# A change to a kernel

A Trainium2 kernel in raw Bass. Each change is traced through the code before it is run; then its result is given, and at the end why.

## The inputs

From the reference program:

~~~python
D_MODEL = 1024
BATCH = 1
SEQ = 512
DEPTH = 2
DEC_BATCH = 8
DEC_SEQ = 1
PAST_LEN = 1024
PAGE_SIZE = 128
N_MIXERS = 2
N_NSA_LAYERS = (DEPTH + 1) // 2
N_SSM_LAYERS = DEPTH // 2
N_HEADS = 16
HEAD_DIM = 64
N_KV_HEADS = 4
GROUP = N_HEADS // N_KV_HEADS
CMP_BLOCK = 32
CMP_STRIDE = 16
CMP_RATIO = CMP_BLOCK // CMP_STRIDE
SEL_BLOCK = 64
TOP_N = 16
WINDOW = 512
Q_CHUNK = 64
ROPE_THETA = 10000.0
Q_W = N_HEADS * HEAD_DIM
KV_W = N_KV_HEADS * HEAD_DIM
IN_W = Q_W + 6 * KV_W + 3 * N_HEADS
SSM_GROUP = 16
SSM_GROUPS = D_MODEL // SSM_GROUP
SSM_STATE = 64
D_FF = 4 * D_MODEL
EPS = 1e-6
NEG = -1e30
FORCE = 1e9
kernel_name = 'nsa_s5_hybrid_decoder_step'
~~~

The reference program's inputs, by name, type and shape:

~~~text
x_prompt: float32 [1, 512, 1024]
x_sample: float32 [8, 1, 1024]
cache_kv_cmp: float32 [1, 80, 128, 2, 4, 64]
cache_kv_sel: float32 [1, 80, 128, 2, 4, 64]
cache_kv_win: float32 [1, 8, 512, 2, 4, 64]
state_ssm: float32 [1, 8, 2, 64, 64]
page_table: int32 [8, 8]
norm_g: float32 [2, 4, 1024]
mlp_w1: float32 [2, 1024, 4096]
mlp_w2: float32 [2, 4096, 1024]
nsa_w_in: float32 [1, 1024, 2608]
nsa_w_o: float32 [1, 1024, 1024]
nsa_cmp_w1: float32 [1, 2, 2048, 64]
nsa_cmp_w2: float32 [1, 2, 64, 64]
nsa_cmp_pe: float32 [1, 2, 32, 64]
s5_a_re: float32 [1, 64, 64]
s5_a_im: float32 [1, 64, 64]
s5_log_dt: float32 [1, 64]
s5_b_re: float32 [1, 64, 64, 16]
s5_b_im: float32 [1, 64, 64, 16]
s5_c_re: float32 [1, 64, 16, 64]
s5_c_im: float32 [1, 64, 16, 64]
s5_d: float32 [1, 1024]
s5_w_glu: float32 [1, 1024, 1024]
s5_b_glu: float32 [1, 1024]
~~~

## The kernel

This version passes the check below. Parts that the changes do not touch are left out, as marked.

~~~python
from contextlib import ExitStack, contextmanager
import numpy as np
import concourse.bass as bass
from concourse import mybir
F32 = mybir.dt.float32
I32 = mybir.dt.int32
ACT = mybir.ActivationFunctionType
ALU = mybir.AluOpType
AX = mybir.AxisListType
P = 128
D = 1024
SEQ = 512
# ... lines 13 to 16 left out
QT = SEQ // P
DFF = 4 * D
KF = DFF // P
NH, HD, NKV, GRP = 16, 64, 4, 4
# ... lines 21 to 25 left out
WIN = 512
# ... lines 27 to 35 left out
BIG = 1e30
G, CH, NS = 64, 16, 64
# ... lines 38 to 40 left out
def constants():
    half = HD // 2
# ... lines 43 to 46 left out
    rows = np.zeros((P, QT + 1, 2, half), np.float32)
# ... lines 48 to 56 left out
    causal = np.where(np.arange(SEQ)[None, :] - (SEQ - P) > q[:, None], BIG, 0.0).astype(np.float32)
# ... lines 58 to 76 left out
        self.nc, self.ctx, self.dram, self.sems = nc, ctx, dram, []
        self.psum = ctx.enter_context(nc.psum_tensor("psum", [P, 8, 512], F32))
    def buf(self, name, shape, dt=F32, ctx=None):
        return (ctx or self.ctx).enter_context(self.nc.sbuf_tensor(name, shape, dt))
    def place(self, name, shape, offset, dt=F32):
        return self.nc.alloc_sbuf_tensor_at(name, shape, dt, offset=self.base + offset)
    def sem(self, name):
        self.sems.append(self.nc.alloc_semaphore(name=name))
        return self.sems[-1]
# ... lines 86 to 94 left out
NG = 512
# ... lines 96 to 101 left out
def stage_out_mlp(c, layer, w_mix, x, y, places, first, tables):
    nc, ps = c.nc, c.psum
# ... lines 104 to 124 left out
    squared, added, summed, rooted, recip, scaled, joined, h_squared, h_added = (
# ... lines 126 to 134 left out
        at = (layer * 4 + which) * KD + k
# ... lines 136 to 159 left out
        at = q % 2 * P
        return w[(3 + q // 2) % 2], at, NG // 2 + at
    def down_slot(d):
        at = d % 2 * (NG // 2)
# ... lines 164 to 177 left out
    with nc.Block() as block:
        @block.sync
        def _(sp):
            stored = 0
            for j in range(1, 2 + GROUPS_U):
# ... lines 183 to 191 left out
                for n in range(2 * j - 4, 2 * j - 2) if j >= 2 else ():
                    b, half = divmod(n, 2)
                    rows = slice(0, WIN // 2) if half == 0 else slice(WIN // 2, WIN - 1)
# ... lines 195 to 500 left out
        def _(dve):
            ve = nc.vector
            def add(r, n, h):
# ... lines 504 to 703 left out
def stage_glu_mlp(c, layer, w_mix, x, y, places, first, bias):
    nc, ps = c.nc, c.psum
# ... lines 706 to 723 left out
    squared, added, summed, rooted, recip, scaled, joined = (
# ... lines 725 to 729 left out
    y_turned, act_kept, dve_kept, y_written = (c.sem(f"{name}_y_{s}") for s in ("turned", "kept_act", "kept_dve", "written"))
# ... lines 731 to 733 left out
        at = (layer * 4 + which) * KD + k
# ... lines 735 to 741 left out
    sums = c.place(f"{name}_w_sums", [P, 2, 4, KC, P], places["sums"])
# ... lines 743 to 753 left out
        at = q % 2 * P
        return w[(3 + q // 2) % 2], at, NG // 2 + at
    def down_slot(d):
        at = d % 2 * (NG // 2)
# ... lines 758 to 761 left out
    with nc.Block() as block:
        @block.sync
        def _(sp):
# ... lines 765 to 786 left out
            for kk in range(2):
                half = slice(kk * NG, (kk + 1) * NG)
                for t in (2, 3, 4):
# ... lines 790 to 795 left out
                    dst = c.dram["y_prompt"][0, t * P:(t + 1) * P, half] if t < QT else c.dram["y_sample"][:, 0, half]
# ... lines 797 to 1064 left out
        def _(dve):
            ve = nc.vector
            def add(r, n, h):
# ... lines 1068 to 1248 left out
def stage_project(c):
    nc, ps = c.nc, c.psum
# ... lines 1251 to 1254 left out
    turned, h_kept, x_kept, preset = c.sem("x_turned"), c.sem("h_kept"), c.sem("x_kept"), c.sem("x_preset")
# ... lines 1256 to 1273 left out
    with ExitStack() as mine:
# ... lines 1275 to 1291 left out
        with nc.Block() as block:
            @block.sync
            def _(sp):
# ... lines 1295 to 1325 left out
                for i, b in enumerate(ORDER_KV):
                    for t in range(QT + 1):
                        sp.wait_ge(roped, 8 + i * (QT + 1) + t + 1)
                        if t < QT:
                            dst = c.dram[f"{names[b]}_prompt"][0, 0, t * P:(t + 1) * P].rearrange("t s h d -> t (s h d)")
                        elif b < 2:
                            dst = c.dram[f"{names[b]}_sample"][0, :, 0].rearrange("t s h d -> t (s h d)")
                        else:
                            dst = c.dram["kv_win_sample"][0, :, WIN - 1].rearrange("t s h d -> t (s h d)")
# ... lines 1335 to 1444 left out
            def _(act):
                act.wait_ge(preset, 2)
                for i in range(2 * (QT + 1)):
# ... lines 1448 to 1452 left out
                    if kk == 1:
                        if t >= 1:
                            act.wait_ge(squared, t)
                        nc.scalar.activation(junk[0:n], xr[0:n, t, :], ACT.Square, accum_out=stat[0:n, 0, t:t + 1]).then_inc(squared, 1)
                act.wait_ge(squared, QT + 1)
                nc.scalar.activation(stat[:, 1, 0:QT], stat[:, 0, 0:QT], ACT.Sqrt, scale=1.0 / D, bias=c.eps[:]).then_inc(rooted, 1)
                nc.scalar.activation(stat[0:NB, 1, QT:], stat[0:NB, 0, QT:], ACT.Sqrt, scale=1.0 / D, bias=c.eps[0:NB]).then_inc(rooted, 1)
                act.wait_ge(spread, 1)
                nc.scalar.mul(rs[:, 0:SEQ], ps[:, 7, :], -SCALE * D)
                nc.scalar.mul(rs[:, SEQ:T], ps[:, 6, 0:NB], -SCALE * D).then_inc(rs_kept, 1)
                step = nq
                act.wait_ge(inverse, 4)
                for i, b in enumerate(ORDER_KV):
                    for t in range(QT + 1):
                        n = rows_of(t)
                        if t == 1:
# ... lines 1469 to 1471 left out
                            nc.scalar.copy(parts, ps[:, 7, :]).then_inc(parts_kept, 1)
                        act.wait_ge(filled, step + 1)
                        nc.scalar.mul(c.kv[0:n, t, b, :], ps[0:n, step % 6, :], rs_tok[0:n, 0, t:t + 1]).then_inc(freed, 1)
# ... lines 1475 to 1481 left out
            def _(dve):
# ... lines 1483 to 1492 left out
                nc.vector.tensor_reduce(sel[:], c.ident[:].rearrange("p (q b) -> p b q", q=4)[:, 32 - NB:], AX.X, ALU.add).then_inc(sel_made, 1)
                dve.wait_ge(g_kept, 1)
                for i in range(2 * (QT + 1)):
                    t, kk = i // 2, i % 2
                    n = rows_of(t)
                    dve.wait_ge(turned, i + 1)
# ... lines 1499 to 1502 left out
                for rows, ts in ((slice(0, P), slice(0, QT)), (slice(0, NB), slice(QT, QT + 1))):
                    nc.vector.reciprocal(rs_tok[rows, 0, ts], stat[rows, 1, ts]).then_inc(inverse, 1)
                dve.wait_ge(inverse, 2)
                for rows, ts in ((slice(0, P), slice(0, QT)), (slice(0, NB), slice(QT, QT + 1))):
                    nc.vector.tensor_scalar(rs_tok[rows, 1, ts], rs_tok[rows, 0, ts], -1.0, None, ALU.mult).then_inc(inverse, 1)
                for t in range(QT + 1):
                    n = rows_of(t)
                    nc.vector.tensor_scalar(diag[0:n, t, 0:n], c.ident[0:n, 0:n], rs_tok[0:n, 0, t:t + 1], None, ALU.mult).then_inc(diag_made, 1)
                def rope_q(m):
# ... lines 1512 to 1519 left out
                    nc.vector.tensor_add(c.qrT[:, m, :], c.qrT[:, m, :], tmp[:]).then_inc(roped, 1)
# ... lines 1521 to 1573 left out
def compress_first_loads(c, sp):
    for kv in range(2):
        w = c.dram["nsa_cmp_w1"][0, kv].rearrange("(r t d) e -> r d t e", r=2, d=HD)
        for r in range(2):
            for copy in range(2):
                sp.dma_start(c.cmp_w1[copy * HD:(copy + 1) * HD, kv, :, r], w[r]).then_inc(c.cmp_w_ready, 16)
# ... lines 1580 to 1584 left out
def stage_compress(c):
    nc, ps = c.nc, c.psum
# ... lines 1587 to 1590 left out
    turned, kept, summed = c.sem("cmp_turned"), [c.sem("cmp_kept_dve"), c.sem("cmp_kept_act")], c.sem("cmp_summed")
# ... lines 1592 to 1596 left out
    with ExitStack() as mine:
        xt = c.buf("cmp_xt", [P, 2, STRIDE, 2 * P], ctx=mine)
        PE0 = 2 * NSUBP
        bias = c.buf("cmp_bias", [P, 2, 2], ctx=mine)
# ... lines 1601 to 1605 left out
        first = [min(n for n, x in enumerate(turns) if x[0] == i) for i in range(steps)] + [len(turns)]
        def wait_kept(eng, n):
            for e in range(2):
                if (n + 1 - e) // 2 > 0:
                    eng.wait_ge(kept[e], (n + 1 - e) // 2)
        def empty(eng, copy, n):
            i, q, hp = turns[n]
            if n == first[i] + n % 2 and i >= 2:
                eng.wait_ge(summed, i - 1)
            eng.wait_ge(turned, n + 1)
            w = 4 * PAGE // STRIDE
            at = hp * shape_of(i)[0] * w + q * w
            copy(xt[:, i % 2, :, at:at + w], ps[:, n % 3, :].rearrange("p (x t) -> p t x", t=STRIDE)).then_inc(kept[n % 2], 1)
        with nc.Block() as block:
# ... lines 1620 to 1631 left out
            def _(pe):
                new_keys_pe(pe)
                pe.wait_ge(w_ready, 16 * 13)
                nc.tensor.transpose(ps[0:HD, 7, 0:4 * STRIDE], pe_rows[:], c.ident[0:4 * STRIDE, 0:4 * STRIDE]).then_inc(pe_turned, 1)
                def tail(i):
# ... lines 1637 to 1642 left out
                    if kv == 0:
                        cols = NKV * nb * nk
                        nc.tensor.matmul(ps[:, 7, 0:cols], w2[:, 0].rearrange("e a f -> e (a f)"), g[:, 0:cols],
                                         start=True, stop=True).then_inc(out_filled, 1)
                    else:
                        for b in range(nb):
                            for h in range(NKV):
                                at = (h * nb + b) * nk
                                mm = nc.tensor.matmul(ps[0:nk, 7, (b * NKV + h) * HD:(b * NKV + h + 1) * HD],
                                                      g[:, at:at + nk], w2[:, 1, 0, :], start=True, stop=True)
                        mm.then_inc(out_filled, 1)
                def turn(n):
                    i, q, hp = turns[n]
                    u, kv = divmod(i, 2)
                    g = (u - 1) * quads + q
                    if u >= 1 and kv == 0 and hp == 0:
# ... lines 1659 to 1661 left out
                    cols = slice(kv * KVW + hp * P, kv * KVW + hp * P + P)
                    for j in range(4):
                        src = quad_slot(c, g)[:, j, cols] if u >= 1 else c.kv[:, j, 0, cols]
                        mm = nc.tensor.transpose(ps[:, n % 3, j * P:(j + 1) * P], src, c.ident[:])
                    mm.then_inc(turned, 1)
                    if u >= 1 and kv == 1 and hp == 1:
                        pe.wait_ge(turned, n + 1)
                        pe.sem_inc(quad_read, 1)
                def product(i, t):
                    nq, nb, per, nk = shape_of(i)
                    cols = 2 * nb * per
                    if t == 0:
                        wait_kept(pe, first[i + 1])
# ... lines 1675 to 1684 left out
                for i in range(steps + 1):
                    done = 0
                    here = range(first[i], first[i + 1]) if i < steps else range(0)
# ... lines 1688 to 1701 left out
            def _(act):
                def finish(i):
                    kv = i % 2
                    nq, nb, per, nk = shape_of(i)
                    cols = NKV * nb * nk
# ... lines 1707 to 1712 left out
                    for z in range(2):
                        bank = ps[HD:P, 3 + i % 2 * 2 + z, 0:2 * nb * per].rearrange("p (a b n) -> p a b n", a=2, b=nb)
                        for b in range(nb):
                            ins = nc.scalar.activation(t[:, z, :, b], bank[:, :, b, 1:1 + nk], ACT.Identity, bias=bias[HD:P, 1, kv:kv + 1])
# ... lines 1717 to 1721 left out
                for i in range(steps):
                    for n in range(first[i], first[i + 1]):
                        if n % 2 == 1:
                            empty(act, nc.scalar.copy, n)
# ... lines 1726 to 1729 left out
            def _(dve):
# ... lines 1731 to 1735 left out
                def keep_bias(kv):
                    dve.wait_ge(summed, kv + 1)
                    bank = ps[:, 3 + 2 * kv, PE0:PE0 + 2]
                    nc.vector.tensor_copy(bias[HD:P, 0, kv:kv + 1], bank[0:HD, 0:1]).then_inc(bias_done, 1)
                    dve.wait_ge(bias_done, kv + 1)
                    nc.vector.tensor_add(bias[HD:P, 1, kv:kv + 1], bank[HD:P, 1:2], bias[HD:P, 0, kv:kv + 1]).then_inc(bias_kept, 1)
                def copy_out(i):
# ... lines 1743 to 1746 left out
                    if kv == 0:
                        v = bank[:, 0:NKV * nb * nk].rearrange("p (h b n) -> p h b n", h=NKV, b=nb)
                        if u == 0:
                            nc.vector.tensor_copy(c.kcp[:], v[:, :, 0, :]).then_inc(out_kept, 1)
                        else:
                            for half in range(2):
                                for a in range(2):
                                    ins = nc.vector.tensor_copy(c.kcs[half * HD:(half + 1) * HD, a, 2 * u - 2:2 * u, :],
                                                                v[half * HD:(half + 1) * HD, 2 * a + half])
# ... lines 1756 to 1761 left out
                def add(i):
                    nq, nb, per, nk = shape_of(i)
                    dve.wait_ge(shifted, i + 1)
                    t = tmp[:, i % 2, 0:NKV * nb * nk].rearrange("p (a z b n) -> p z a b n", z=2, a=2, b=nb)
# ... lines 1766 to 1770 left out
                for i in range(steps):
                    for n in range(first[i], first[i + 1]):
                        if n % 2 == 0:
                            empty(dve, nc.vector.tensor_copy, n)
                    if 1 <= i <= 2:
                        keep_bias(i - 1)
                    if i >= 1:
                        add(i - 1)
                    if i >= 2:
                        copy_out(i - 2)
                add(steps - 1)
                copy_out(steps - 2)
                copy_out(steps - 1)
KP = 32
# ... lines 1785 to 1798 stand in the diff
        kT = c.buf("att_kT", [P, 2, NKV, SEQ], ctx=mine)
        kcz = c.buf("attc_kcz", [P, NKV, 2, KP], ctx=mine)
# ... lines 1801 to 1808 stand in the diff
        sc = old[:, 0:NKV * SEQ].rearrange("p (h x) -> p h x", h=NKV)
        pcT = old[:, NKV * SEQ:2 * NKV * SEQ].rearrange("p (h x) -> p h x", h=NKV)
        def rows_k(h):
# ... lines 1812 to 1817 stand in the diff
            @block.tensor
# ... lines 1819 to 1861 stand in the diff
                    if h >= 1:
                        pe.wait_ge(o_kept, 2 * h)
                    for t in range(QT):
                        mm = nc.tensor.transpose(ps[:, 7, t * P:(t + 1) * P], sc[:, h, t * P:(t + 1) * P], c.ident[:])
                    mm.then_inc(c_turned, 1)
                for n in range(4):
                    kind, a = divmod(n, 2)
                    for t in range(QT):
                        mm = nc.tensor.transpose(ps[:, n, t * P:(t + 1) * P], c.kv[:, t, 1 + kind, a * P:(a + 1) * P], c.ident[:])
                    mm.then_inc(k_turned, 1)
                def scores_c(h):
                    for j in range(GRP // 2):
                        for t in range(QT):
# ... lines 1875 to 1877 left out
                    mm.then_inc(c_scored, 1)
                pe.wait_ge(spread, 2)
                scores_c(0)
                scores_c(1)
                for e in range(2):
                    pe.wait_ge(k_kept[e], 4)
                scores(0)
                scores_c(2)
                for e in range(2):
                    pe.wait_ge(k_kept[e], 8)
                scores(1)
                scores_c(3)
                for n in range(2, NU + LAG_PV):
# ... lines 1891 to 1902 stand in the diff
            @block.vector
            def _(dve):
                def keep_odd(n):
                    hp, kind, i = unit(n)
                    dve.wait_ge(turned[1], n + 1)
# ... lines 1908 to 1914 stand in the diff
                    dve.wait_ge(c_link, 3 * h + 1)
                    nc.vector.tensor_scalar_max(ctot[:, h], ctot[:, h], 1e-20).then_inc(c_link, 1)
                def weight_c(h):
                    dve.wait_ge(c_link, 3 * h + 2)
                    nc.vector.reciprocal(ctot[:, h], ctot[:, h]).then_inc(c_link, 1)
                    dve.wait_ge(c_link, 3 * h + 3)
                    gate = c.gates[:, 0:QT, :].rearrange("p t (h w) -> p t h w", w=3)[:, :, h * GRP:(h + 1) * GRP, 0]
                    tg = ctot[:, h].rearrange("p (t g) -> p t g", t=QT)
                    nc.vector.tensor_mul(tg, tg, gate).then_inc(c_weight, 1)
                def weigh_c(h):
                    dve.wait_ge(c_weight, h + 1)
                    nc.vector.tensor_mul(rows_k(h), rows_k(h), wide(ctot[:, h])).then_inc(c_scaled, 1)
                for n in range(4):
                    kind, a = divmod(n, 2)
                    dve.wait_ge(k_turned, n + 1)
                    for to in range(2):
                        nc.vector.tensor_copy(kT[to * HD:(to + 1) * HD, kind, 2 * a, :], ps[0:HD, n, :]).then_inc(k_kept[0], 1)
                def mask_c(h):
                    dve.wait_ge(c_scored, NKV)
                    for j in range(2):
                        src = ps[:, 4 + h, j * QT * 2 * KP:(j + 1) * QT * 2 * KP].rearrange("p (t w k) -> p t w k", t=QT, w=2)
                        dst = sc[:, h].rearrange("p (t g k) -> p t g k", t=QT, k=KP)[:, :, 2 * j:2 * j + 2]
                        mask = c.cmask[:].rearrange("p (t k) -> p t k", t=QT).unsqueeze(2).to_broadcast([P, QT, 2, KP])
                        nc.vector.tensor_add(dst, src, mask).then_inc(c_masked, 1)
                def least_c(h):
                    dve.wait_ge(c_masked, 2 * h + 2)
                    nc.vector.tensor_reduce(clow[:, h], rows_k(h), AX.X, ALU.min).then_inc(c_least, 1)
                    dve.wait_ge(c_least, 2 * h + 1)
                    nc.vector.tensor_scalar_min(clow[:, h], clow[:, h], BIG / 10).then_inc(c_least, 1)
                def lower_c(h):
                    dve.wait_ge(c_least, 2 * h + 2)
                    nc.vector.tensor_sub(rows_k(h), rows_k(h), wide(clow[:, h])).then_inc(c_subbed, 1)
                for n in range(NU + LAG):
                    if n < NU:
                        hp, kind, i = unit(n)
                        w = (i + 1) * P
                        dve.wait_ge(scored, n + 1)
# ... lines 1952 to 1972 stand in the diff
                    if n == 2:
                        mask_c(2)
                    if n == 3:
# ... lines 1976 to 1990 stand in the diff
                def keep_even(n):
                    hp, kind, i = unit(n)
                    act.wait_ge(turned[0], n + 1)
# ... lines 1994 to 2000 stand in the diff
                    for to in range(2):
                        nc.scalar.copy(kT[to * HD:(to + 1) * HD, kind, 2 * a + 1, :], ps[HD:P, n, :]).then_inc(k_kept[1], 1)
                act.wait_ge(cleared, 2)
                for g in range(GRP):
                    nc.scalar.copy(vcz[32 * g:32 * g + NCP, :, g // 2, g % 2 * HD:(g % 2 + 1) * HD],
                                   c.vcp[0:NCP, :].rearrange("p (h d) -> p h d", h=NKV)).then_inc(v_spread, 1)
                for n in range(NU + LAG_PV + 1):
                    if LAG <= n < NU + LAG:
                        keep_even(n - LAG)
                    if n < NU:
                        hp, kind, i = unit(n)
                        w = (i + 1) * P
# ... lines 2013 to 2037 stand in the diff
                ve.memset(kcz[:], 0.0).then_inc(cleared, 1)
                ve.memset(vcz[:], 0.0).then_inc(cleared, 1)
                pool.wait_ge(cleared, 2)
                for w in range(2):
# ... lines 2042 to 2047 stand in the diff
                sp.wait_ge(c.h_stored, 16)
                cache.first_selected(sp)
                sp.wait_ge(k_turned, 4)
                cache.first_windows(sp)
NKC = PAST // P
NWC = WIN // P
NC_S = NKC + NWC
def sample_query_parts(c):
    nc, ps = c.nc, c.psum
    cleared, put, gates_out, k_turned = c.sem("sq_cleared"), c.sem("sq_put"), c.sem("sq_gates"), c.sem("sq_k_turned")
    k_kept = c.sem("sq_k_kept")
    def pool_part(pool):
        for b in range(NB):
            pool.dma_start(c.gates_s[b * NH:(b + 1) * NH, :],
                           c.gates[b:b + 1, QT, :].rearrange("o (h w) -> o h w", w=3)).then_inc(gates_out, 16)
        nc.gpsimd.memset(c.qz[:], 0.0).then_inc(cleared, 1)
        pool.wait_ge(cleared, 1)
        for which, src in enumerate((c.qT, c.qrT)):
            flat = c.qz[:, which].rearrange("p a b x -> p a (b x)")
            for t in range(KD):
                a, kv2 = t // 4, t // 2 % 2
                for par in range(2):
                    h = 2 * t + par
                    base = flat[kv2 * HD:(kv2 + 1) * HD, a, :]
                    dst = bass.AP(base.tensor, base.offset + h, [list(base.ap[0]), [P + NH, NB]])
                    nc.gpsimd.tensor_copy(dst, src[par * HD:(par + 1) * HD, t, SEQ:T]).then_inc(put, 1)
        pool.wait_ge(gates_out, 16 * NB)
    def pe_part(pe):
        for which in range(2):
            for a in range(2):
                mm = nc.tensor.transpose(ps[:, 6, (which * 2 + a) * NB:(which * 2 + a + 1) * NB],
                                         c.kv[0:NB, QT, 1 + which, a * P:(a + 1) * P], c.ident[0:NB, 0:NB])
# ... lines 2080 to 2086 left out
class SampleCache:
# ... lines 2088 to 2096 left out
        self.more = None
    def dead(self, q):
        row, half = ((0, 0), (0, 1), (1, 0), (2, 0))[q]
        return self.c.kv[:, 0:QT, row, half * KVW:(half + 1) * KVW]
# ... lines 2101 to 2105 left out
        at = 16 * {(0, 1): 0, (1, 2): 1, (1, 0): 2, (1, 1): 3}[j, part] + 4 * q
        return self.more[:, at:at + 4]
    def v_slots(self, b, n):
        region, at = divmod(b * NC_S + 4 * n, 16)
# ... lines 2110 to 2117 left out
        at = b * NPAGE + j
# ... lines 2119 to 2122 left out
    def page(self, value, kv):
        rows = self.sel_pages[bass.ds(value, 1), :, :].rearrange("g t x -> (g t) x")
        return rows[:, kv * KVW:(kv + 1) * KVW]
    def first_selected(self, sp):
        for q in range(4):
            b, dst = 2 * q, self.k_slots(0, 0, q)
            for i in range(4):
                value = self.values[b][i] if b in self.OWN["sp"] else self.table(sp, b, i)
                sp.dma_start(dst[:, i, :], self.page(value, 0)).then_inc(self.k_landed[0][0][0], 16)
# ... lines 2132 to 2136 left out
    def keys(self, eng, j, part, q):
        b, dst = 2 * q + j, self.k_slots(j, part, q)
        if part == 2:
            self.window_keys(eng, j, q, q % 2)
        else:
            for i in range(4):
                eng.dma_start(dst[:, i, :], self.page(self.values[b][part * 4 + i], 0)).then_inc(self.k_landed[j][part][q % 2], 16)
    def rows_values(self, eng, b, turned):
        for n in range(3):
            dst = self.v_slots(b, n)
            if self.v_free(b, n):
                eng.wait_ge(turned, self.v_free(b, n))
            if n == 0:
                eng.dma_start(dst, self.win[b, :, :, KVW:]).then_inc(self.v_landed[b], 16)
            else:
                for i in range(4):
                    eng.dma_start(dst[:, i, :], self.page(self.values[b][4 * n - 4 + i], 1)).then_inc(self.v_landed[b], 16)
def stage_sample_attention(c, cache):
    nc, ps = c.nc, c.psum
# ... lines 2156 to 2159 left out
    turned, kept, scored, s_done = c.sem("sa_turned"), [c.sem("sa_kept_act"), c.sem("sa_kept_dve")], c.sem("sa_scored"), c.sem("sa_scores_done")
    link = c.sem("sa_link")
    low_ready, exped, weighed = ([c.sem(f"sa_{x}_{w}") for w in ("cmp", "win", "sel")] for x in ("low", "exped", "weighed"))
    imp_in, imp_out, o_done, o_kept, o_rows = (c.sem(f"sa_{x}") for x in ("imp_in", "imp_out", "o_done", "o_kept", "o_rows"))
    p_turned, p_kept = ([c.sem(f"sa_p_{x}_{w}") for w in ("cmp", "win", "sel")] for x in ("turned", "kept"))
    with ExitStack() as mine:
        cache.more = c.buf("sa_more", [P, 72, KVW], ctx=mine)
        kT = c.buf("sa_kT", [P, KT, 512], ctx=mine)
# ... lines 2168 to 2170 left out
        s_win = c.buf("sa_s_win", [P, WIN + NB], ctx=mine)
        s_cmp = c.buf("sa_s_cmp", [P, NCS], ctx=mine)
        low = c.buf("sa_low", [P, 3], ctx=mine)
        tot = c.buf("sa_tot", [P, 3], ctx=mine)
        drop = c.buf("sa_drop", [P, 4, NSEL], ctx=mine)
        one = c.buf("sa_one", [P, 4], ctx=mine)
        pc = c.causal[:, 0:2 * P].rearrange("p (i x) -> p i x", i=2)
        pT = kT[:, 0:3, :].rearrange("p q (j x) -> p (q j) x", x=P)
        pn = c.causal[0:NB, 2 * P:4 * P].rearrange("p (i x) -> p i x", i=2)
# ... lines 2180 to 2185 left out
        with nc.Block() as block:
            @block.sync
            def _(sp):
# ... lines 2189 to 2191 left out
                for b in cache.OWN["sp"]:
                    cache.rows_values(sp, b, turned)
                load_first_weights(c, sp)
                sp.wait_ge(turned, 16)
                sp.dma_start(c.hT[:].rearrange("p k t -> p (k t)"), c.scratch_h).then_inc(c.h_back, 16)
            @block.gpsimd
            def _(pool):
# ... lines 2199 to 2201 left out
                for b in cache.OWN["pool"]:
                    cache.rows_values(pool, b, turned)
            @block.tensor
            def _(pe):
# ... lines 2206 to 2222 left out
                def turn(n):
# ... lines 2224 to 2230 left out
                    if n >= 3:
                        pe.wait_ge(kept[(n - 3) % 2], (n - 3) // 2 + 1)
# ... lines 2233 to 2235 left out
                    mm.then_inc(turned, 1)
                def products(g):
                    for e in range(2):
                        pe.wait_ge(kept[e], 2 * (g + 1))
# ... lines 2240 to 2244 left out
                    mm.then_inc(scored, 4)
                for g in range(NSET):
# ... lines 2247 to 2250 left out
                    if g == 3:
                        pe.wait_ge(imp_in, 1)
                        nc.tensor.transpose(ps[0:NCS, 6, 0:P], s_cmp[:], c.ident[:]).then_inc(imp_out, 1)
# ... lines 2254 to 2259 left out
                    if g == 8:
                        pe.wait_ge(weighed[0], 1)
                        nc.tensor.transpose(ps[0:NCS, 6, 2 * P:3 * P], s_cmp[:], c.ident[:]).then_inc(p_turned[0], 1)
# ... lines 2263 to 2270 left out
                pe.wait_ge(weighed[1], 1)
                turn_p(1, s_win, s_win[:, WIN:], 6, 0)
                pe.wait_ge(weighed[2], 1)
# ... lines 2274 to 2304 left out
            def keep(eng, copy, n):
                eng.wait_ge(turned, n + 1)
                if n >= KT:
                    eng.wait_ge(scored, 4 * ((n - KT) // 4 + 1))
                copy(kT[:, n % KT, :], ps[:, 3 + n % 3, :]).then_inc(kept[n % 2], 1)
            @block.scalar
            def _(act):
                def weights(w, s):
                    act.wait_ge(low_ready[w], 1)
                    nc.scalar.activation(s[:], s[:], ACT.Exp, scale=-1.0, bias=low[:, w:w + 1],
                                         accum_out=tot[:, w:w + 1]).then_inc(exped[w], 1)
# ... lines 2316 to 2323 left out
            def _(dve):
# ... lines 2325 to 2330 left out
                def weigh(w, s):
                    gate = c.gates_s[:, (0, 2, 1)[w]:(0, 2, 1)[w] + 1]
                    dve.wait_ge(exped[w], 1)
                    linked(nc.vector.reciprocal(tot[:, w:w + 1], tot[:, w:w + 1]))
                    nc.vector.tensor_scalar(s[:], s[:], tot[:, w:w + 1], gate, ALU.mult, ALU.mult).then_inc(weighed[w], 1)
# ... lines 2336 to 2352 left out
                nc.vector.tensor_reduce(low[:, 0:1], s_cmp[:], AX.X, ALU.min).then_inc(low_ready[0], 1)
                for n in range(1, 4 * NSET, 2):
                    keep(dve, nc.vector.tensor_copy, n)
                    if n == 4 * 2 + 3:
                        dve.wait_ge(exped[0], 1)
                        linked(nc.vector.reciprocal(tot[:, 0:1], tot[:, 0:1]))
                        nc.vector.tensor_scalar(s_cmp[:], s_cmp[:], tot[:, 0:1], None, ALU.mult).then_inc(imp_in, 1)
                    if n == 4 * 4 + 3:
# ... lines 2361 to 2363 left out
                        nc.vector.tensor_scalar(s_cmp[:], s_cmp[:], c.gates_s[:, 0:1], None, ALU.mult).then_inc(weighed[0], 1)
# ... lines 2365 to 2369 left out
                    if n == 4 * 9 + 3:
                        dve.wait_ge(p_turned[0], 1)
                        nc.vector.tensor_copy(pc[0:NCS, 1, :], ps[0:NCS, 6, 2 * P:3 * P]).then_inc(p_kept[0], 1)
                        dve.wait_ge(scored, 4 * 8)
                        linked(nc.vector.tensor_copy(s_win[:, 0:WIN], ps[:, 2, :]))
                        nc.vector.tensor_reduce(low[:, 1:2], s_win[:], AX.X, ALU.min).then_inc(low_ready[1], 1)
                    if n == 4 * 10 + 3:
                        dve.wait_ge(scored, 4 * 10)
                        select(0)
                weigh(1, s_win)
                dve.wait_ge(scored, 4 * 12)
                select(1)
                nc.vector.tensor_reduce(low[:, 2:3], s_sel[:], AX.X, ALU.min).then_inc(low_ready[2], 1)
                dve.wait_ge(p_turned[1], 1)
                nc.vector.tensor_copy(pT[:, NKC:NC_S, :], ps[:, 6, :].rearrange("p (i x) -> p i x", x=P)).then_inc(p_kept[1], 1)
                nc.vector.tensor_copy(pn[:, 1, :], ps[0:NB, 7, 2 * P:3 * P]).then_inc(p_kept[1], 1)
                weigh(2, s_sel)
                for h in range(2):
                    dve.wait_ge(p_turned[2], h + 1)
                    nc.vector.tensor_copy(pT[:, 4 * h:4 * h + 4, :], ps[:, 3 + h, :].rearrange("p (i x) -> p i x", x=P)).then_inc(p_kept[2], 1)
# ... lines 2390 to 2392 left out
                for b in range(NB):
                    dve.wait_ge(v_read, 4 * (b // 4 + 1))
                    rows = slice(32 * (b % 4), 32 * (b % 4) + NH)
# ... lines 2396 to 2414 left out
        c.gates = c.buf("gates", [P, QT + 1, 3 * NH], ctx=outer)
# ... lines 2416 to 2418 left out
        c.oT = c.xT
# ... lines 2420 to 2432 left out
QK = GP // KD
# ... lines 2434 to 2438 left out
    for _ in range(parts - 1):
# ... lines 2440 to 2446 left out
        self.eng, self.sem, self.n = eng, c.sem(name), 0
# ... lines 2448 to 2451 left out
class SsmTables:
    def __init__(self, c):
        nc = c.nc
        self.c, at = c, c.place
# ... lines 2456 to 2489 left out
        self.pw_ready, self.c_turned, self.c_kept = c.sem("sd_powers_ready"), c.sem("sd_c_turned"), c.sem("sd_c_kept")
# ... lines 2491 to 2511 left out
        for dst, src in ((self.drow, dram["s5_d"]), (self.grow, norm)):
# ... lines 2513 to 2540 left out
        at = (L - 1 - t) * CH
# ... lines 2542 to 2550 left out
        c, nc, ps = self.c, self.c.nc, self.c.psum
# ... lines 2552 to 2557 left out
    def pe_tables(self, pe, k):
        c, nc, ps = self.c, self.c.nc, self.c.psum
# ... lines 2560 to 2565 left out
        for q in range(QK):
            for i in range(2):
                for w in range(2):
                    rows = slice(w * NS, (w + 1) * NS)
# ... lines 2570 to 2577 left out
    def act_start(self, act):
        nc, dt = self.c.nc, self.dt
        act.wait_ge(self.dt_loaded, 16)
        for w in range(2):
            half = slice(w * NS, (w + 1) * NS)
# ... lines 2583 to 2588 left out
    def act_c(self, act):
        nc, ps = self.c.nc, self.c.psum
        for i in range(2):
            for b in range(2):
                act.wait_ge(self.c_turned, 2 * i + b + 1)
                for w in range(2):
                    rows = slice(w * NS, (w + 1) * NS)
# ... lines 2596 to 2601 left out
        nc, ps = self.c.nc, self.c.psum
# ... lines 2603 to 2609 left out
        nc, ps = self.c.nc, self.c.psum
# ... lines 2611 to 2622 left out
        c, ve = self.c, self.c.nc.vector
# ... lines 2624 to 2644 left out
        src = z[:, 0]
# ... lines 2646 to 2704 left out
    def pool(self, pool, mix_done, up_done):
        c, ve = self.c, self.c.nc.gpsimd
# ... lines 2707 to 2721 left out
        for w in range(2):
            rows = slice(w * NS, (w + 1) * NS)
# ... lines 2724 to 2768 left out
        for n in range(6):
            w, src, dst = 1 << n, v[n % 2], v[(n + 1) % 2]
            ta, tb = (x[:, 0:GP * w].rearrange("p (q s) -> p q s", s=w) for x in self.tmp)
            x, out = rot[:, :, :, 0:w], rot[:, :, :, w:2 * w]
            def turned(i):
# ... lines 2774 to 2788 left out
class Ssm:
    def __init__(self, c, tables, joined, h_squared, y_scaled, rooted):
        at = c.place
# ... lines 2792 to 2795 left out
        self.scanned, self.turned_back, self.tz_in, self.y_done, self.y_kept = (c.sem(f"ss_{x}") for x in ("scanned", "turned_back", "tz_in", "y_done", "y_kept"))
# ... lines 2797 to 2836 left out
    def pe(self, pe):
        c, nc, ps, ut, z, tz = self.c, self.c.nc, self.c.psum, self.ut, self.z, self.tz
        U = 0
        Z = (2, 4, 2, 6, 4, 2, 6, 6)
        S = (6, 4, 2, 6, 4, 2, 6, 6)
# ... lines 2842 to 2912 left out
        def state_outputs(k):
# ... lines 2914 to 2916 left out
            for q in range(QK):
                for i in range(2):
                    for w in range(2):
                        rows = slice(w * NS, (w + 1) * NS)
# ... lines 2921 to 2997 left out
    def act(self, act):
        c, nc, ps = self.c, self.c.nc, self.c.psum
# ... lines 3000 to 3026 left out
        def keep_states(n):
# ... lines 3028 to 3030 left out
            dst = self.orow[:, 4 * n:4 * n + 4, :] if n < 4 else self.lrow
            nc.scalar.copy(dst, ps[0:GP, 6 + n % 2, 0:(4 if n < 4 else 2) * P].rearrange("p (j x) -> p j x", x=P)).then_inc(self.st_kept, 1)
        rows = self.rt[:].rearrange("p k (q s) -> p (k q) s", q=QK)
# ... lines 3034 to 3074 left out
        c, nc, ps, rot, rs = self.c, self.c.nc, self.c.psum, self.c.rot, self.rs
        t2, xs = self.t2, self.xs
        Z = (2, 4, 2, 6, 4, 2, 6, 6)
        S = (6, 4, 2, 6, 4, 2, 6, 6)
# ... lines 3079 to 3126 left out
        for i, at in enumerate((P - CH, 0)):
# ... lines 3128 to 3149 left out
        ve = nc.gpsimd
# ... lines 3151 to 3188 left out
        c.ident = c.buf("ident", [P, P])
        c.causal = c.buf("causal", [P, SEQ])
# ... lines 3191 to 3233 left out
def kernel(**inputs):
# ... lines 3235 to 3238 left out
    for name, value in [*inputs.items(), *constants().items()]:
        a = np.ascontiguousarray(value)
        arrays[f"in_{name}"] = a
        dram[name] = nc.dram_tensor(f"in_{name}", a.shape, mybir.dt.from_np(a.dtype), kind="ExternalInput").ap()
    for name, shape in OUTPUTS:
        dram[name] = nc.dram_tensor(f"out_{name}", shape, F32, kind="ExternalOutput").ap()
# ... lines 3245 to 3247 left out
~~~

## The check

Each version is built for the chip and then run in the instruction-level simulator with its race detector on. The run must end, and the outputs must be finite and agree with the reference within bounds. A version can fail by a data race, a semaphore race, a deadlock, NaN or inf, wrong values, a read of memory that it has not written, or a refusal by the build. The simulator fills memory that was never written with NaN and refuses most reads of bytes that still belong to an earlier tile.

## Change 1, to the kernel above

~~~diff
--- before.py
+++ after.py
@@ -1785,14 +1785,14 @@
 def stage_prompt_attention(c, cache):
     nc, ps = c.nc, c.psum
     NU = NH // 2 * 2 * QT
-    LAG, LAG_PV = 3, 5
-    PR = 4
+    LAG, LAG_PV = 4, 6
+    PR = 5
     ORDER = (3, 0, 2, 1)
     k_turned, k_kept, spread = c.sem("att_k_turned"), [c.sem("att_k_kept_dve"), c.sem("att_k_kept_act")], c.sem("attc_spread")
     cleared, v_spread = c.sem("attc_cleared"), c.sem("attc_v_spread")
     c_scored, c_masked, c_least, c_subbed, c_exped, c_link, c_weight, c_scaled, c_turned, c_kept = (
         c.sem(f"attc_{x}") for x in ("scored", "masked", "least", "subbed", "exped", "link", "weight", "scaled", "turned", "kept"))
-    scored, lowered, exped, recip, weighed = (c.sem(f"att_{x}") for x in ("scored", "lowered", "exped", "recip", "weighed"))
+    scored, lowered, exped, recip = (c.sem(f"att_{x}") for x in ("scored", "lowered", "exped", "recip"))
     scaled, turned, kept = ([c.sem(f"att_{x}_{par}") for par in ("even", "odd")] for x in ("scaled", "turned", "kept"))
     o_filled, o_kept = c.sem("att_o_filled"), c.sem("att_o_kept")
     with ExitStack() as mine:
@@ -1801,8 +1801,8 @@
         vcz = c.buf("attc_vcz", [P, NKV, 2, P], ctx=mine)
         pr = c.buf("att_p", [P, PR, 2, SEQ], ctx=mine)
         pT = c.buf("att_pT", [P, 2, 2, QT, SEQ], ctx=mine)
-        low = c.buf("att_low", [P, 4, 2], ctx=mine)
-        tot = c.buf("att_tot", [P, 4, 2], ctx=mine)
+        low = c.buf("att_low", [P, PR, 2], ctx=mine)
+        tot = c.buf("att_tot", [P, PR, 2], ctx=mine)
         clow = c.buf("attc_low", [P, NKV, QT * GRP], ctx=mine)
         ctot = c.buf("attc_tot", [P, NKV, QT * GRP], ctx=mine)
         old = c.qT[:].rearrange("p k t -> p (k t)")
@@ -1812,6 +1812,10 @@
             return sc[:, h].rearrange("p (t g k) -> p (t g) k", t=QT, k=KP)
         def wide(x):
             return x.unsqueeze(2).to_broadcast([P, QT * GRP, KP])
+        def score_bank(n, par):
+            return (2 * n + par) % 3
+        def turn_bank(n, par):
+            return 3 + n % 2 * 2 + par
         def unit(n):
             return n // (2 * QT), n // QT % 2, ORDER[n % QT]
         with nc.Block() as block:
@@ -1819,43 +1823,47 @@
             def _(pe):
                 def scores(n):
                     hp, kind, i = unit(n)
-                    if n >= 2:
-                        pe.wait_ge(lowered, 2 * n - 2)
+                    if n >= 1:
+                        pe.wait_ge(lowered, 2 * n - 1)
                     for par in range(2):
                         rows = slice(par * HD, par * HD + HD)
-                        mm = nc.tensor.matmul(ps[:, 2 * (n % 2) + par, 0:(i + 1) * P], c.qrT[rows, hp, i * P:(i + 1) * P],
+                        mm = nc.tensor.matmul(ps[:, score_bank(n, par), 0:(i + 1) * P], c.qrT[rows, hp, i * P:(i + 1) * P],
                                               kT[rows, kind, hp // 2, 0:(i + 1) * P], start=True, stop=True)
                     mm.then_inc(scored, 1)
                 def turn(n):
                     hp, kind, i = unit(n)
                     for par in range(2):
                         pe.wait_ge(scaled[par], n + 1)
-                        if n >= 1:
-                            pe.wait_ge(kept[par], n)
-                        for j in range(i + 1):
-                            mm = nc.tensor.transpose(ps[:, 4 + par, j * P:(j + 1) * P], pr[:, n % PR, par, j * P:(j + 1) * P], c.ident[:])
-                        mm.then_inc(turned[par], 1)
+                        if n >= 2:
+                            pe.wait_ge(kept[par], n - 1)
+                    for j in range(i + 1):
+                        for other in range(2):
+                            for par in range(2):
+                                z = par ^ other
+                                rows, at = slice(z * HD, (z + 1) * HD), j * P + z * HD
+                                mm = nc.tensor.transpose(ps[:, turn_bank(n, par), at:at + HD], pr[rows, n % PR, par, j * P:(j + 1) * P],
+                                                         c.ident[rows, rows])
+                                if j == i and other == 1:
+                                    mm.then_inc(turned[par], 1)
                 def values(n):
                     hp, kind, i = unit(n)
                     h = hp // 2
                     if kind == 0:
-                        if hp >= 2:
-                            pe.wait_ge(o_kept, hp - 1)
-                        if hp % 2 == 1:
+                        if hp >= 1:
+                            pe.wait_ge(o_kept, hp)
+                        if hp % 2 == 0:
                             pe.wait_ge(c_kept, h + 1)
                     for par in range(2):
                         pe.wait_ge(kept[par], n + 1)
                     for j in range(QT):
                         for par in range(2):
-                            mm = nc.tensor.matmul(ps[par * HD:(par + 1) * HD, 6 + hp % 2, j * P:SEQ],
+                            mm = nc.tensor.matmul(ps[par * HD:(par + 1) * HD, 7, j * P:SEQ],
                                                   c.kv[:, j, 1 + kind, KVW + h * HD:KVW + (h + 1) * HD],
                                                   pT[:, kind, par, j, j * P:SEQ], start=(kind == 0 and j == 0), stop=False)
                     if kind == 1:
-                        if hp % 2 == 0:
-                            pe.wait_ge(c_kept, h + 1)
                         if hp == 0:
                             pe.wait_ge(v_spread, GRP)
-                        mm = nc.tensor.matmul(ps[:, 6 + hp % 2, :], vcz[:, h, hp % 2], pcT[:, h, :], start=False, stop=True)
+                        mm = nc.tensor.matmul(ps[:, 7, :], vcz[:, h, hp % 2], pcT[:, h, :], start=False, stop=True)
                     mm.then_inc(o_filled, 1)
                 def turn_c(h):
                     pe.wait_ge(c_scaled, h + 1)
@@ -1891,12 +1899,10 @@
                     if n < NU:
                         scores(n)
                     if n == LAG:
-                        pe.wait_ge(c_masked, 4)
+                        pe.wait_ge(c_masked, 2 * NKV)
                     if LAG <= n < NU + LAG:
                         turn(n - LAG)
-                    if n == QT + 3:
-                        pe.wait_ge(c_masked, 2 * NKV)
-                    if n % (4 * QT) == 2 * QT + 3 and n < NU:
+                    if n % (4 * QT) == 2 * QT and n < NU:
                         turn_c(n // (4 * QT))
                     if n >= LAG_PV and (n - LAG_PV) % QT == QT - 1:
                         values(n - LAG_PV)
@@ -1908,7 +1914,7 @@
                     if n // QT >= 2:
                         dve.wait_ge(o_filled, n // QT - 1)
                     nc.vector.tensor_copy(pT[:, kind, 1, 0:i + 1, i * P:(i + 1) * P],
-                                          ps[:, 5, 0:(i + 1) * P].rearrange("p (j q) -> p j q", q=P)).then_inc(kept[1], 1)
+                                          ps[:, turn_bank(n, 1), 0:(i + 1) * P].rearrange("p (j q) -> p j q", q=P)).then_inc(kept[1], 1)
                 def total_c(h):
                     dve.wait_ge(c_exped, h + 1)
                     nc.vector.tensor_reduce(ctot[:, h], rows_k(h), AX.X, ALU.add).then_inc(c_link, 1)
@@ -1952,21 +1958,14 @@
                         for par in range(2):
                             if n >= PR:
                                 dve.wait_ge(turned[par], n - PR + 1)
-                            nc.vector.tensor_tensor_reduce(pr[:, n % PR, par, 0:w], ps[:, 2 * (n % 2) + par, 0:w], c.causal[:, SEQ - w:SEQ], 1.0,
-                                                           3e38, ALU.add, ALU.min, low[:, n % 4, par:par + 1]).then_inc(lowered, 1)
+                            nc.vector.tensor_tensor_reduce(pr[:, n % PR, par, 0:w], ps[:, score_bank(n, par), 0:w], c.causal[:, SEQ - w:SEQ], 1.0,
+                                                           3e38, ALU.add, ALU.min, low[:, n % PR, par:par + 1]).then_inc(lowered, 1)
                     if n >= LAG:
                         keep_odd(n - LAG)
                     if 1 <= n <= NU:
                         m = n - 1
-                        hp, kind, i = unit(m)
-                        w = (i + 1) * P
                         dve.wait_ge(exped, 2 * m + 2)
-                        nc.vector.reciprocal(tot[:, m % 4], tot[:, m % 4]).then_inc(recip, 1)
-                        dve.wait_ge(recip, m + 1)
-                        gate = c.gates[:, i, :].rearrange("p (h w) -> p h w", w=3)[:, 2 * hp:2 * hp + 2, 1 + kind]
-                        nc.vector.tensor_mul(tot[:, m % 4], tot[:, m % 4], gate).then_inc(weighed, 1)
-                        dve.wait_ge(weighed, m + 1)
-                        nc.vector.tensor_scalar(pr[:, m % PR, 0, 0:w], pr[:, m % PR, 0, 0:w], tot[:, m % 4, 0:1], None, ALU.mult).then_inc(scaled[0], 1)
+                        nc.vector.reciprocal(tot[:, m % PR], tot[:, m % PR]).then_inc(recip, 1)
                     if n == 1:
                         mask_c(0)
                         mask_c(1)
@@ -1976,15 +1975,15 @@
                         mask_c(3)
                     if n < NU:
                         h, r = divmod(n, 4 * QT)
+                        if r == 1:
+                            least_c(h)
+                        if r == 2:
+                            lower_c(h)
                         if r == QT:
-                            least_c(h)
+                            total_c(h)
                         if r == QT + 1:
-                            lower_c(h)
-                        if r == QT + 3:
-                            total_c(h)
-                        if r == 2 * QT:
                             weight_c(h)
-                        if r == 2 * QT + 1:
+                        if r == QT + 2:
                             weigh_c(h)
             @block.scalar
             def _(act):
@@ -1994,7 +1993,7 @@
                     if n // QT >= 2:
                         act.wait_ge(o_filled, n // QT - 1)
                     nc.scalar.copy(pT[:, kind, 0, 0:i + 1, i * P:(i + 1) * P],
-                                   ps[:, 4, 0:(i + 1) * P].rearrange("p (j q) -> p j q", q=P)).then_inc(kept[0], 1)
+                                   ps[:, turn_bank(n, 0), 0:(i + 1) * P].rearrange("p (j q) -> p j q", q=P)).then_inc(kept[0], 1)
                 for n in range(4):
                     kind, a = divmod(n, 2)
                     act.wait_ge(k_kept[0], 2 * (n + 1))
@@ -2013,25 +2012,19 @@
                         for par in range(2):
                             act.wait_ge(lowered, 2 * n + par + 1)
                             nc.scalar.activation(pr[:, n % PR, par, 0:w], pr[:, n % PR, par, 0:w], ACT.Exp, scale=-1.0,
-                                                 bias=low[:, n % 4, par:par + 1], accum_out=tot[:, n % 4, par:par + 1]).then_inc(exped, 1)
-                    if 1 <= n <= NU:
-                        m = n - 1
-                        act.wait_ge(weighed, m + 1)
-                        hp, kind, i = unit(m)
-                        w = (i + 1) * P
-                        nc.scalar.mul(pr[:, m % PR, 1, 0:w], pr[:, m % PR, 1, 0:w], tot[:, m % 4, 1:2]).then_inc(scaled[1], 1)
-                    if n % (4 * QT) == QT + 2 and n < NU:
+                                                 bias=low[:, n % PR, par:par + 1], accum_out=tot[:, n % PR, par:par + 1]).then_inc(exped, 1)
+                    if n % (4 * QT) == QT - 1 and n < NU:
                         h = n // (4 * QT)
                         act.wait_ge(c_subbed, h + 1)
                         nc.scalar.activation(sc[:, h], sc[:, h], ACT.Exp, scale=-1.0).then_inc(c_exped, 1)
-                    if n % (4 * QT) == 2 * QT + 3 and n < NU:
+                    if n % (4 * QT) == 2 * QT and n < NU:
                         h = n // (4 * QT)
                         act.wait_ge(c_turned, h + 1)
                         nc.scalar.copy(pcT[:, h, :], ps[:, 7, :]).then_inc(c_kept, 1)
                     if n >= LAG_PV and (n - LAG_PV) % (2 * QT) == 0 and n > LAG_PV:
                         hp = (n - LAG_PV) // (2 * QT) - 1
                         act.wait_ge(o_filled, 2 * (hp + 1))
-                        nc.scalar.copy(c.oT[:, hp, 0:SEQ], ps[:, 6 + hp % 2, :]).then_inc(o_kept, 1)
+                        nc.scalar.copy(c.oT[:, hp, 0:SEQ], ps[:, 7, :]).then_inc(o_kept, 1)
             @block.gpsimd
             def _(pool):
                 ve = nc.gpsimd
@@ -2042,6 +2035,14 @@
                     rows = slice(w * HD, (w + 1) * HD)
                     ve.tensor_copy(kcz[rows, :, w, 0:NCP], c.kcp[rows]).then_inc(spread, 1)
                 cache.read_table(pool, "pool")
+                for n in range(NU):
+                    hp, kind, i = unit(n)
+                    w = (i + 1) * P
+                    pool.wait_ge(recip, n + 1)
+                    for par in range(2):
+                        gate = (2 * hp + par) * 3 + 1 + kind
+                        ve.tensor_scalar(pr[:, n % PR, par, 0:w], pr[:, n % PR, par, 0:w], tot[:, n % PR, par:par + 1],
+                                         c.gates[:, i, gate:gate + 1], ALU.mult, ALU.mult).then_inc(scaled[par], 1)
             @block.sync
             def _(sp):
                 cache.read_table(sp, "sp")
~~~

### Trace

1. Hunks in order.
 - Constants: `LAG, LAG_PV = 4, 6`, `PR = 5`; semaphore `weighed` goes.
 - `low`, `tot` get PR slots; `pr` grows with PR.
 - New `score_bank` (banks 0-2) and `turn_bank` (banks 3-6).
 - `scores`, `turn`, `values`: new banks and waits; `turn` now makes 64-row transposes; outputs use bank 7 only.
 - Main PE loop: the `c_masked` wait becomes 8 at n=4; `turn_c` moves to n%16==8.
 - DVE: gate product and even scaling go; `least_c`, `lower_c`, `total_c`, `weight_c`, `weigh_c` move to r=1,2,4,5,6.
 - ACT: odd scaling goes; compressed exp at n%16==3, pcT copy at n%16==8, output copy from bank 7.
 - Pool: a new loop scales both heads and increments `scaled`.

2. Score banks. Score s=2n+par uses bank s%3, whose former tenant is s-3. Scores(n) needs 2n-3 and 2n-2 read, so `lowered` must be 2n-1, which is what `pe.wait_ge(lowered, 2 * n - 1)` asks. Scores(1): banks 2 and 0, wait 1. Scores(2): banks 1 and 2, wait 3. Scores(63): banks 0 and 1, wait 125, covering s=123 and 124. Scores(0) follows `k_kept` 4, which frees banks 0 and 1; scores(1) follows `k_kept` 8, which frees 2 and 3. The new wait in scores(1) sits in the preamble; DVE lowers unit 0 after `scored` 1, already issued, so nothing circles.

3. Do turn banks meet the compressed scores in banks 4-7? `mask_c` adds 2 to `c_masked` for each head, so 8 means all four are read. PE waits for 8 at n=4 before turn(0). DVE reaches `mask_c(3)` at n=3, needing `scored` 4, and scores(3) was issued before that wait. Scores(4) needs `lowered` 7, also from DVE trip 3. The removed wait at n==QT+3 is subsumed.

4. Turn bank reuse. Turn(n) uses 3,4 for even n and 5,6 for odd n; the former tenant is n-2. `pe.wait_ge(kept[par], n - 1)` means units 0..n-2 were copied. Turn(2) waits for 1, turn(63) for 62. ACT and DVE read `turn_bank(n, 0)` and `turn_bank(n, 1)`, the same function, in distinct banks.

5. The 64-row transposes. Input `pr[rows, ..., j*P:(j+1)*P]` is [64,128], identity `c.ident[rows, rows]` is [64,64] on the same partitions, output [128,64] at column j*128+z*64: the z half of the transposed block. Both z are covered for each par, so the result equals the former 128-square one.
 Do two row tiles write one bank at once? The Trainium skill's PSUM page says different row tiles writing one bank × quadrant concurrently collide. The sequence is A/row0, B/row64, A/row64, B/row0, then A/row0 again. The two neighbours that change row tile without changing bank never stand together: A/row64 comes behind B/row64 on the same rows, and that one began after A/row0; the next A/row0 comes behind B/row0 on the same rows. The TensorE page gives matmuls starting and ending in program order. So the second writer of A's bank starts streaming only after an intervening equal-length instruction on its own row tile has streamed, and that one started after the first writer. The skill gives no explicit rule for this spacing, so some risk remains.

6. Completion counts. `turned[par]` is incremented at j==i, other==1, once for each par per unit; being that par's last transpose, in-order completion covers the earlier ones.

7. `pr` reuse at depth 5. DVE at n waits `turned[par]` ≥ n-4, so unit n-5 is transposed. First at n=5 with 1; last at n=63 with 59. Unit n-5 transposed implies `scaled`, hence pool done, hence `recip` and the exp done. That also covers `low` n%5 before the DVE rewrite and `tot` n%5 before ACT rewrites it after `lowered`.

8. The pool loop. DVE waits `exped` 2m+2, takes the reciprocal and increments `recip` once; pool waits n+1. The exp output of both heads and `tot` are therefore complete. Operands are all SBUF: `pr`, `tot`, `c.gates`, with two fp32 [P,1] scalars of one dtype. The gate column (2hp+par)*3+1+kind equals the former view's [2hp+par, 1+kind]. Consecutive pool instructions touch different par, so the Q7 core skew warned of on the GPSIMD page has no pair to hit. The removed waits on `weighed` guarded only removed instructions.

9. Bank 7 shared by `turn_c` and outputs. Values run at PE n=9,13,17,21,25,...; turn_c at 8,24,40,56. Turn_c(0) precedes values(3), which waits `c_kept` 1 (ACT n=8). Turn_c(1) at 24 follows values(15) at 21 and waits `o_kept` 2, made by ACT at 14 and 22. Values(19) at 25 has hp=2, waiting `o_kept` 2 and `c_kept` 2. So no transpose falls between a kind 0 and its kind 1 group, and no written bits are cleared mid-sum. For hp=1, values(11) waits `o_kept` 1; pcT for head 0 was already waited for by hp=0. Last: values(63) at n=69, ACT copies hp=7 at n=70 with `o_filled` 16.

10. Compressed chain. Head 0: mask at DVE n=1, `least_c` later in n=1 (`c_masked` 2), lower n=2, ACT exp n=3, total n=4, weight 5, weigh 6, PE turn 8. Head 1: 17, 18, ACT 19, 20, 21, 22, PE 24. Every producer trip is earlier than its consumer trip.

11. Deadlock round trips. In PE trip n, turn(n-4) needs recip n-3 (DVE trip n-3) and copies of units up to n-6 (trips ≤ n-2). DVE and ACT trip n copy unit n-4 after PE trip n, and DVE lowers unit n first, needing only scores(n). pT reuse: keep(8) at trip 12 waits `o_filled` 1 from PE trip 9; keep(24) at trip 28 waits for 5 from trip 25. PE trip 9 needs ACT trip 8, which needs PE trip 8. No cycle. DVE ends at n=67 with keep(63).

12. Space. `pr` grows by 4096 B, `low` and `tot` by 8 B each. The stage's own buffers come to about 75 KB; the sample stage's `sa_more` alone is 73728 B, with `kT` of at least 6144 B and `s_win` besides, so the printed sizes show it larger. The full total cannot be formed because lines are left out.

13. Weighing. No fault was found. The riskiest new access is two row tiles alternating in one turn bank, closed by the `z = par ^ other` interleave; next is bank 7's double use, closed by `o_kept` and `c_kept`. The version is expected to pass.

Verdict before the run: it passes the check (chance of passing: 86 in 100).

### Result

The version failed with a data race.

~~~text
PsumBankConflict: PSUM bank conflict (core 0): PE WRITE(psum) and the earlier PE WRITE(psum) both use PSUM bank 3, partitions 0-31, and nothing orders them: the earlier instruction is PE instruction #1055 and engine PE is only synchronized with PE instructions through #1052. PSUM collision: two Tensor Engine matmuls from different row tiles (stationary operands at SBUF partitions 0 and 64, tiling mode 64x128) write the same PSUM bank quadrant (partitions 0-127 and 0-127) without ordering. The PE array runs different row tiles of one tiling mode concurrently; on trn2 this is NRT error 1004 (PSUM_COLLISION) at 4 or more fp32 columns per matmul and silently wrong sums at 1-2 columns.
Prior Instruction I-3276 :  PE Matmult wait:S[att_scaled_odd]>=1 out=[dt.float32@psum_set+1536:[[4096, 128], [1, 64]]] in=[dt.float32@ident_set:[[128, 64], [1, 64]], dt.float32@att_p_set:[[5120, 64], [1, 128]]] start_tensor_calc=True stop_tensor_calc=True is_transpose=True tile_size=(64, 128) tile_position=(0, 0) 
Current Instruction I-3278 :  PE Matmult out=[dt.float32@psum_set+1600:[[4096, 128], [1, 64]]] in=[dt.float32@ident_set+8256:[[128, 64], [1, 64]], dt.float32@att_p_set+327680:[[5120, 64], [1, 128]]] start_tensor_calc=True stop_tensor_calc=True is_transpose=True tile_size=(64, 128) tile_position=(64, 0) 
~~~

## Trying a fix

The message sets I-3276 against I-3278, both in `turn(0)`. I-3276 (PE #1055) is j=0, other=0, par=0, z=0: ident rows from 0, `psum_set+1536`, which is bank 3 column 0. I-3278 is other=1, par=0, z=1: ident and `pr` rows from 64 (327680 = 64*5120), `+1600`, bank 3 column 64. One odd-head transpose stands between them and no semaphore does; PE is known complete only through #1052. The line `z = par ^ other` sets it off: step 5 saw the row tiles but took spacing for ordering. Bank 4, and banks 5 and 6 for odd units, have the same slip. A repair must keep unordered row tiles out of one bank. Four separate banks per unit would break the two-unit rotation, so 128-row transposes are used. `scores` already gives its two row tiles separate banks.

~~~diff
--- before.py
+++ after.py
@@ -1837,13 +1837,8 @@
                         if n >= 2:
                             pe.wait_ge(kept[par], n - 1)
-                    for j in range(i + 1):
-                        for other in range(2):
-                            for par in range(2):
-                                z = par ^ other
-                                rows, at = slice(z * HD, (z + 1) * HD), j * P + z * HD
-                                mm = nc.tensor.transpose(ps[:, turn_bank(n, par), at:at + HD], pr[rows, n % PR, par, j * P:(j + 1) * P],
-                                                         c.ident[rows, rows])
-                                if j == i and other == 1:
-                                    mm.then_inc(turned[par], 1)
+                    for par in range(2):
+                        for j in range(i + 1):
+                            mm = nc.tensor.transpose(ps[:, turn_bank(n, par), j * P:(j + 1) * P], pr[:, n % PR, par, j * P:(j + 1) * P], c.ident[:])
+                        mm.then_inc(turned[par], 1)
                 def values(n):
                     hp, kind, i = unit(n)
~~~

Each transpose now spans all 128 rows, so no turn bank receives two row tiles, and the same 128-column blocks are filled. `turned[par]` still rises once per head and unit, after that head's last transpose; no buffer grows. Score banks change row tile only after `lowered`. The remaining risk is a fault hidden behind this early stop, in bank 7's sharing or the pool loop; recounting their waits found none. Chance of passing: 88 in 100.

The patched version passed the check.

The passing run confirms that 128-row transposes clear the conflict and that nothing behind it, bank 7 and the pool loop included, stops the check; the patched version was not run on a chip. The patch cures the fault: each turn bank now has one row tile. It gives up the 64-row transposes and their interleaving of the two heads, and keeps the rest of the change.

## Why change 1 failed

The rule comes from the message and the Trainium skill's PSUM page: different row tiles of one tiling mode may not write one bank × quadrant at the same time, and software must order them. The earlier `turn` used full 128-row transposes, so it never put two row tiles into one bank.

Chip: unclear, not run. The skill measures error 1004 for overlapping writes of at least 4 columns, and these have 64. Whether the instruction between them always separates the two in time is not settled.

The trace in hindsight. Step 5 reached the right lines and asked the right question, then closed it wrongly: "The two neighbours that change row tile without changing bank never stand together". That is true of the order, but the checker demands an ordering, and non-adjacency gives none.

The step built its spacing argument on "matmuls starting and ending in program order". The TensorE page says matmuls on different row groups run concurrently, starting about 4 ns apart, so ordered starts and ends still allow overlap. The claim that the middle instruction spaces them rests on equal lengths and timing, which no wait enforces.

The printed `turn` has no wait inside its j loop. Tabling bank against `z` would have shown both row tiles in bank 3. Step 5 even recorded a remaining risk, yet step 13 called it "closed by the `z = par ^ other` interleave".

The deciding counts in steps 2, 4, 7 and 9 hold on recount. Step 11's "needing only scores(n)" is incomplete: from n=5 the lowering also waits for `turned[par]` ≥ n-4, as step 7 says. PE trip n-1 supplies that, so its conclusion stands. Step 10's "Every producer trip is earlier than its consumer trip" is too wide: head 0's `mask_c` and `least_c` share DVE trip 1, where program order and the wait for `c_masked` 2 order them.

To carry over. When a full-height transpose or matmul is split into row tiles, list the row tile and PSUM bank of each write. Two row tiles of one tiling mode in one bank × quadrant need a real ordering, which issue order or an interleaved instruction does not supply.
